# A change to a kernel

A Trainium2 kernel in raw Bass. Each change is traced through the code before it is run; then its result is given, and at the end why.

## The inputs

From the reference program:

~~~python
D_MODEL = 1024
BATCH = 1
SEQ = 1024
DEPTH = 1
HEAD_DIM = 64
ATTN_HEADS = 8
ATTN_W = ATTN_HEADS * HEAD_DIM
CONV_W = 256
MEM_HEADS = 4
MEM_W = MEM_HEADS * HEAD_DIM
MIX_W = ATTN_W + CONV_W + MEM_W
N_MEM = 256
DILATED_PATTERNS = ((128, 1), (512, 4), (2048, 16))
ROPE_THETA = 500000.0
ROT_DIM = HEAD_DIM // 4
CONV_K = 31
FFN_CONV_K = 3
D_FF = 2816
IN_COLS = 3 * ATTN_W + 2 * CONV_W + MEM_W
SPLITS = (ATTN_W, 2 * ATTN_W, 3 * ATTN_W, 3 * ATTN_W + 2 * CONV_W)
NORM_EPS = 1e-6
NEG_INF = -1e30
GRID_W = 64
CTX_LEN = 256
ROPE_THETA_2 = 10000.0
F32 = jnp.float32
A_HEADS = 4
A_QK = HEAD_DIM
A_V = 2 * HEAD_DIM
A_QBLOCK = 128
B_HEADS = 4
B_DK = HEAD_DIM // 2
B_DV = HEAD_DIM
B_GATE_RANK = 16
B_GATE_TAU = 16.0
B_CHUNK = 64
C_HEADS = 4
C_DH = HEAD_DIM
NA_ROWS = 8
NA_COLS = 16
A_WIDTH = A_HEADS * A_V
B_WIDTH = B_HEADS * B_DV
C_WIDTH = C_HEADS * C_DH
MIX_WIDTH = A_WIDTH + B_WIDTH + C_WIDTH
IN_WIDTH = sum(IN_SIZES)
N_GROUPS = 4
EXPERTS_PER_GROUP = 8
TOP_K = 2
def setup_inputs(seed=0):
    out = dict(first_inputs(seed))
    for name, value in second_inputs(seed + 1).items():
        if name != "x":
            out[name + "_2"] = value
    return out
def setup_inputs(seed=0):
    import zlib
    import numpy as np
    out = dict(_drawn_inputs(seed))
    spreads = {}
    factors = {'mix_norm_g': 5.757,
     'mem_norm_g': 8.0,
     'q_norm_g': 8.0,
     'k_norm_g': 8.0,
     'mq_norm_g': 8.0,
     'mk_norm_g': 8.0,
     'conv_dw_b': 4.134,
     'conv_ln_g': 5.199,
     'conv_ln_b': 6.263,
     'ffn_norm_g': 3.53,
     'ffn_dw_b': 3.458,
     'b_mod_2': 2.802,
     'norm1_g_2': 8.0,
     'norm2_g_2': 5.651,
     'diff_lambda_2': 4.728,
     'diff_sub_g_2': 43.133,
     'gla_w_decay_2': 3.892,
     'gla_b_decay_2': 8.0,
     'gla_norm_g_2': 8.0,
     'na_rel_bias_2': 64.0,
     'b_router_group_2': 8.0,
     'b_router_expert_2': 27.761,
     'final_g_2': 8.823}
    for name, (base, spread) in spreads.items():
        noise = np.random.default_rng([zlib.crc32(name.encode()), seed]).standard_normal(out[name].shape)
        drawn = base * np.exp(spread * noise) if base else spread * noise
        out[name] = jnp.asarray(drawn.astype(out[name].dtype))
    for name, factor in factors.items():
        out[name] = (out[name] * factor).astype(out[name].dtype)
    return out
~~~

## The kernel

This version passes the check below. Parts that the changes do not touch are left out, as marked.

~~~python
from contextlib import ExitStack
import numpy as np
import concourse.bass as bass
from concourse import mybir
F32 = mybir.dt.float32
I32 = mybir.dt.int32
U32 = mybir.dt.uint32
U8 = mybir.dt.uint8
ACT = mybir.ActivationFunctionType
ALU = mybir.AluOpType
AX = mybir.AxisListType
P = 128
T = 1024
# ... lines 14 to 16 left out
NCTX = 256
FF = 2816
KF = FF // P
BANK = 512
EPS = 1e-6
NEG = -1e30
SCALE = 64.0 ** -0.5
class Phase:
    def __init__(self, nc, tag):
        self.nc, self.tag, self.ctx, self.sems = nc, tag, ExitStack(), []
# ... lines 27 to 32 left out
    def sb(self, name, shape, dt=F32):
        return self.ctx.enter_context(self.nc.sbuf_tensor(f"{self.tag}_{name}", shape, dt))
    def ps(self, name, shape, dt=F32):
        return self.ctx.enter_context(self.nc.psum_tensor(f"{self.tag}_{name}", shape, dt))
    def sem(self, name):
        self.sems.append(self.nc.alloc_semaphore(f"{self.tag}_{name}"))
        return self.sems[-1]
class Steps:
    def __init__(self, eng, sem):
        self.eng, self.sem, self.n, self.i, self.k = eng, sem, 0, None, 0
    def enter(self, i, per):
        self.i, self.per, self.k = i, per, 0
# ... lines 45 to 47 left out
    def done(self, ins):
        ins.then_inc(self.sem, 1)
        if self.i is None:
            self.n += 1
            self.eng.wait_ge(self.sem, self.n)
        else:
            self.k += 1
            self.eng.wait_ge(self.sem, self.i * self.per + (self.n + self.k))
def chunks(n, size=BANK):
    return [(a, min(size, n - a)) for a in range(0, n, size)]
# ... lines 58 to 62 left out
    def __init__(self, nc, sb, tag, w_dram, K, count, first=0):
        self.dram, self.K, self.count, self.first = w_dram, K, count, first
        self.R = 4 if K <= KD else 2
# ... lines 66 to 70 left out
    def start(self, sp):
        for u in range(min(self.R, self.count)):
            self.load(sp, 0, u)
class Loads:
    def __init__(self, copies, weights=None):
        self.copies, self.weights = copies, weights
    def start(self, sp):
        if self.weights:
            self.weights.start(sp)
        for dst, src, sem in self.copies:
            sp.dma_start(dst, src).then_inc(sem, 16)
def head_norm(nc, tag, cst, x, gain, blk=64, eps_rows=None, gate=None, ahead=None):
    tiles = x.shape[1]
    per = P // blk
    window = cst[f"window{blk}"]
    at_ = (window.shape[1] - per) // 2
    with Phase(nc, tag) as ph:
        sq = ph.sb("sq", [P, 2, T])
        rows = ph.sb("rows", [P, tiles, TT, per])
        wide = ph.sb("wide", [P, 2, T])
        sums = ph.ps("sums", [P, tiles, BANK])
# ... lines 92 to 98 left out
        with nc.Block() as block:
            if ahead:
                @block.sync
                def _(sp):
                    ahead.start(sp)
# ... lines 104 to 139 left out
            def _(dve):
# ... lines 141 to 149 left out
                def widen(i):
                    dve.wait_ge(rooted, i + 1)
                    V.reciprocal(flat(rows, i), flat(rows, i)).then_inc(inverted, 1)
# ... lines 153 to 155 left out
                    V.tensor_copy(wide[:, i % 2, :].rearrange("p (t h n) -> p t h n", t=TT, h=per), rows[:, i].unsqueeze(
                        3).broadcast_to([P, TT, per, blk])).then_inc(widened, 1)
# ... lines 158 to 169 left out
                    if i:
                        widen(i - 1)
                    if i >= 2:
                        finish(i - 2)
# ... lines 174 to 191 stand in the diff
        groups = [[(u, x) for u in range(2) for x in range(seen)]]
    else:
        groups = [[(u, x) for x in range(a, min(a + 4, seen))] for u in range(2) for a in range(0, seen, 4)]
    ng = len(groups)
    heads = 1 if diff is not None else 2
    with Phase(nc, tag) as ph:
        if scratch is None:
            prob = ph.sb("prob", [P, NP, 2, NS])
        else:
# ... lines 201 to 207 stand in the diff
        mixing = ph.sb("mixing", [P, I, 2])
        if packed:
            s_ps = ph.ps("s_ps", [P, 5, BANK])[:].rearrange("p a n -> p (a n)").rearrange("p (s u n) -> p s u n", s=1, u=2)
        else:
            s_ps = ph.ps("s_ps", [P, SB, 2, wide])
        x_ps = ph.ps("x_ps", [P, 3 if packed else 4, BANK])
# ... lines 214 to 260 stand in the diff
                            pe.wait_ge(half_done, i + 1)
                        mm = nc.tensor.matmul(s_ps[:, i % SB, u, o:o + w], q[r, m, t * P:(t + 1) * P],
                                              keys[s][0][r, m, a:a + w], start=True, stop=True)
                        if packed and u == 0 and o == T:
                            mm.then_inc(half_done, 1)
                    mm.then_inc(s_ready, 1)
                def turn(i):
                    for g, group in enumerate(groups):
                        j = i * ng + g
                        if g == 0 or (diff is None and group[0][0] != groups[g - 1][0][0]):
                            pe.wait_ge(d_ready, i + 1 if diff is not None else 2 * i + group[-1][0] + 1)
                        if j >= 2:
                            pe.wait_ge(t_free, j - 1)
# ... lines 274 to 276 left out
                        mm.then_inc(t_ready, 1)
                def values(j, part=0, of=1):
                    m = j // 2
                    if part == 0:
# ... lines 281 to 303 stand in the diff
                scores(1)
                for i in range(I):
                    if i + 2 < I:
                        scores(i + 2)
                    if PT == 2 and i >= 4:
                        values(i // 4 - 1, i % 4, 4)
                        turn(i)
                        continue
                    if i % 4 == 0 and i:
                        values(i // 4 - 1)
                    turn(i)
# ... lines 315 to 323 stand in the diff
                    nc.scalar.activation(p, p, ACT.Exp, bias=negm[:, i, u:u + 1], scale=-1.0,
                                         accum_out=den[:, i, u:u + 1]).then_inc(p_ready, 1)
                def keep(i, g):
                    t, j = i % tiles, i * ng + g
# ... lines 328 to 346 stand in the diff
                    for g in range(ng):
                        keep(i, g)
            @block.vector
            def _(dve):
                st = Steps(dve, step)
                V = nc.vector
                def top(i, u):
                    m, t = i // tiles, i % tiles
                    if u == 0:
                        dve.wait_ge(s_ready, i + 1)
                        if i >= NP:
# ... lines 358 to 368 stand in the diff
                    if diff is None:
                        for u in range(2):
                            dve.wait_ge(p_ready, 2 * i + u + 1)
                            st.done(V.reciprocal(mixing[:, i, u:u + 1], den[:, i, u:u + 1]))
                            V.tensor_scalar(prob[:, a, u, :], prob[:, a, u, :], mixing[:, i, u:u + 1], None,
                                            ALU.mult).then_inc(d_ready, 1)
                    else:
                        dve.wait_ge(p_ready, 2 * i + 2)
# ... lines 377 to 379 left out
                        V.scalar_tensor_tensor(out=prob[:, a, 0, :], in0=prob[:, a, 1, :], scalar=mixing[:, i, 1:2],
                                               in1=prob[:, a, 0, :], op0=ALU.mult, op1=ALU.add).then_inc(d_ready, 1)
                def result(j):
                    dve.wait_ge(o_ready, j + 1)
                    V.tensor_copy(out[:, j // 2, j % 2 * BANK:j % 2 * BANK + BANK], o_banks[j % PO]).then_inc(o_free, 1)
# ... lines 385 to 397 left out
def dilated_attention(nc, cst, pairs, q, k, v, vc, vc_in, bias, bias_in):
    out = q
    tiles = T // P
    I = pairs * tiles
    NP, PT = 3, 2
    parts = ([("class", c, x) for x in range(2) for c in range(4)] + [("near", t, t % tiles) for t in range(5)])
    with Phase(nc, "a1") as ph:
        prob = ph.sb("prob", [P, NP, 2, 4 * P])
        probT = ph.sb("probT", [P, PT, 2, 4, 4 * P])
        ends = ph.sb("ends", [P, pairs, P])
        negm, den, mixing = (ph.sb(s, [P, I, 2]) for s in ("negm", "den", "mixing"))
        s_ps = ph.ps("s_ps", [P, 2, 2, BANK])
        t_ps = ph.ps("t_ps", [P, 2, BANK])
        o_ps = ph.ps("o_ps", [P, 2, BANK])
        joined, s_ready, max_ready, p_ready, scaled = (ph.sem(s) for s in (
            "joined", "s_ready", "max_ready", "p_ready", "scaled"))
        t_ready, t_free, o_ready, o_free, step = (ph.sem(s) for s in ("t_ready", "t_free", "o_ready", "o_free", "step"))
# ... lines 415 to 419 left out
        with nc.Block() as block:
# ... lines 421 to 486 left out
                def exps(i, u):
                    act.wait_ge(max_ready, 2 * i + u + 1)
                    p = prob[:, i % NP, u, :]
                    nc.scalar.activation(p, p, ACT.Exp, bias=negm[:, i, u:u + 1], scale=-1.0,
                                         accum_out=den[:, i, u:u + 1]).then_inc(p_ready, 1)
                def keep(i, u):
                    if i % 4 == 0 and i // 4 >= PT and u == 0:
                        act.wait_ge(o_ready, i // 4 - PT + 1)
                    act.wait_ge(t_ready, 2 * i + u + 1)
                    nc.scalar.activation(probT[:, i // 4 % PT, u, i % 4, :], t_ps[:, u, :], ACT.Copy).then_inc(t_free, 1)
# ... lines 497 to 507 left out
            def _(dve):
# ... lines 509 to 523 left out
                def scale(i):
                    for u in range(2):
                        dve.wait_ge(p_ready, 2 * i + u + 1)
                        st.done(V.reciprocal(mixing[:, i, u:u + 1], den[:, i, u:u + 1]))
                        p = prob[:, i % NP, u, :]
                        V.tensor_scalar(p, p, mixing[:, i, u:u + 1], None, ALU.mult).then_inc(scaled, 1)
                def result(j):
                    m, half = j // 2, j % 2
                    dve.wait_ge(o_ready, j + 1)
# ... lines 533 to 540 left out
                    ins.then_inc(o_free, 1)
                dve.wait_ge(bias_in, 16)
# ... lines 543 to 545 left out
                for i in range(I):
                    scale(i)
                    if i + 2 < I:
                        top(i + 2, 0)
                        top(i + 2, 1)
# ... lines 551 to 579 stand in the diff
    tiles = [("p", c) for c in order] + [("km", 0), ("km", 1), ("vm", 0), ("vm", 1)] + [("v", t) for t in range(TT)]
    J = {name: j for j, name in enumerate(tiles)}
    wide_items = ["rstd", "mean", "q0", "mrstd", "var", "q1", "q2", "q3", "k0", "k1", "k2", "k3", "m0", "m1", "km"]
    S_no = {name: j for j, name in enumerate(wide_items)}
# ... lines 584 to 586 left out
    with Phase(nc, tag) as ph:
        R = 3
# ... lines 589 to 601 left out
        heads = ph.sb("heads", [40, 8, 64])
        cos, sin = ph.sb("cos", [P, T]), ph.sb("sin", [P, T])
        acc = ph.ps("acc", [P, 2, T])
        S = ph.ps("S", [P, T])
        M = ph.ps("M", [P, T])
        posi = proj[:, 10, :].bitcast(I32)
        ang, turns, red = proj[:, 11, :], proj[:, 12, :], proj[:, 13, :]
        window, most = cst["window64"], 18
# ... lines 610 to 617 left out
        x_squared, sum_added, scaled, tile_done, dve_kept, act_kept, S_ready, S_free, M_ready, M_free = (ph.sem(s) for s in (
            "x_squared", "sum_added", "scaled", "tile_done", "dve_kept", "act_kept", "S_ready", "S_free", "M_ready", "M_free"))
# ... lines 620 to 622 left out
        squared, summed, rooted, inverted, heads_ready, step = (ph.sem(s) for s in (
            "squared", "summed", "rooted", "inverted", "heads_ready", "step"))
# ... lines 625 to 919 left out
                def keep(j):
                    kind, c = tiles[j]
                    dve.wait_ge(tile_done, j + 1)
                    if kind == "p":
                        V.tensor_tensor(proj[:, c, :], acc[:, j % 2, :], rstd[:], ALU.mult).then_inc(dve_kept, 1)
                    else:
                        V.tensor_tensor(km[:, c, :], acc[:, j % 2, 0:NMEM], mrstd[:], ALU.mult).then_inc(dve_kept, 1)
# ... lines 927 to 1000 left out
                    ins = V.tensor_copy(heads[g:g + 8], cst["ident"][g:g + 8, g:g + 8].unsqueeze(2).broadcast_to([8, 8, 64]))
# ... lines 1002 to 1004 left out
                V.tensor_tensor(diag[:], cst["ident"].unsqueeze(1).broadcast_to([P, TT, P]),
                                tok[:].unsqueeze(2).broadcast_to([P, TT, P]), ALU.mult).then_inc(tok_ready, 1)
# ... lines 1007 to 1037 left out
                V.tensor_tensor(diag[:, 0:2, :], cst["ident"].unsqueeze(1).broadcast_to([P, 2, P]),
                                mtok[:].unsqueeze(2).broadcast_to([P, 2, P]), ALU.mult).then_inc(mtok_ready, 1)
# ... lines 1040 to 1085 left out
        low = V[:, KF * P:KF * P + 4 * T].rearrange("p (k t) -> p k t", k=4)
# ... lines 1087 to 1108 left out
        done, dve_kept, act_kept, scaled, squared, sum_added, tok_ready, tok_inverted, rstd_ready, step = (ph.sem(s) for s in (
            "done", "dve_kept", "act_kept", "scaled", "squared", "sum_added", "tok_ready", "tok_inverted", "rstd_ready", "step"))
# ... lines 1111 to 1118 left out
        def slot(x):
            return ring[:, pos[x] % 4, :]
# ... lines 1121 to 1264 left out
                V_.tensor_tensor(diag, cst["ident"].unsqueeze(1).broadcast_to([P, TT, P]),
                                 tok[:].unsqueeze(2).broadcast_to([P, TT, P]), ALU.mult).then_inc(tok_inverted, 1)
# ... lines 1267 to 1329 left out
    pairs = [(10, 11), (0, 1), (2, 3), (4, 5), (12, 13), (14, 15), (6, 16)]
    M = len(pairs)
    order = [8, 9] + [c for pair in pairs for c in pair] + [LOW]
    rows = [(0, t) for t in range(TR)] + [(1, t) for t in (TT, TT + 1)] + [(1, t) for t in range(TT)]
# ... lines 1334 to 1343 left out
    def place(c):
        return {8: 0, 9: 1, LOW: 0}[c] if c in (8, 9, LOW) else next(
            2 * ((m + 1) % 2) + pair.index(c) for m, pair in enumerate(pairs) if c in pair)
# ... lines 1347 to 1350 left out
        early = ph.sb("early", [P, 4, T])
# ... lines 1352 to 1364 left out
        spare = hidden[:, KF - 1, BANK:T]
# ... lines 1366 to 1374 left out
        d_ready = [down_ready, ph.sem("d_ready1")]
# ... lines 1376 to 1380 left out
        done, dve_kept, act_kept, c_done, multiplied, summed, squared, sum_added, step = (ph.sem(s) for s in (
            "done", "dve_kept", "act_kept", "c_done", "multiplied", "summed", "squared", "sum_added", "step"))
        prod_done, sum_kept, tsum_ready, wsum_ready = (ph.sem(s) for s in ("prod_done", "sum_kept", "tsum_ready", "wsum_ready"))
        tok_ready, tok_root, tok_inverted, spread, scaled, normed = (ph.sem(s) for s in (
            "tok_ready", "tok_root", "tok_inverted", "spread", "scaled", "normed"))
# ... lines 1386 to 1691 left out
                    V_.tensor_tensor(diag[:, 4 * x:4 * x + 4, :], cst["ident"].unsqueeze(1).broadcast_to([P, 4, P]),
                                     t.unsqueeze(2).broadcast_to([P, 4, P]), ALU.mult).then_inc(tok_inverted, 1)
# ... lines 1694 to 1760 left out
                    def of(j):
                        dve.wait_ge(prod_done, pos["s", m, j] + 1)
                        return bank(("s", m, j))
# ... lines 1764 to 1773 left out
                def turn(y):
                    c = turned[y]
                    dve.wait_ge(swapped[y % 2], 16 * 8 * (y // 2 + 1))
                    V_.tensor_tensor(pr[:, c, :], pr[:, c, :], cos, ALU.mult)
                    st.done(V_.tensor_tensor(partner[:, y % 2, :], partner[:, y % 2, :], sin, ALU.mult))
                    st.done(V_.tensor_tensor(pr[:, c, :], pr[:, c, :], partner[:, y % 2, :], ALU.add))
                    dve.sem_inc(swap_free, 1)
# ... lines 1781 to 1785 left out
                V_.tensor_tensor(cdiag, cst["ident"].unsqueeze(1).broadcast_to([P, 2, P]),
                                 ctok[:].unsqueeze(2).broadcast_to([P, 2, P]), ALU.mult).then_inc(tok_inverted, 1)
# ... lines 1788 to 1804 left out
        step, prod_ready, sum_ready, exp_ready, ready = (ph.sem(s) for s in (
            "step", "prod_ready", "sum_ready", "exp_ready", "ready"))
        with nc.Block() as block:
            @block.scalar
            def _(act):
                act.wait_ge(sum_ready, 1)
                nc.scalar.activation(lam[:], sum_ps[:], ACT.Exp).then_inc(exp_ready, 1)
            @block.tensor
            def _(pe):
                pe.wait_ge(prod_ready, 1)
                nc.tensor.matmul(sum_ps[:], cst["ones"], lam[:], start=True, stop=True).then_inc(sum_ready, 1)
# ... lines 1816 to 1821 left out
                nc.vector.tensor_scalar(sub_g, vecs["sub_g"], 0.8, None, ALU.mult)
# ... lines 1823 to 1830 left out
TT = T // P
# ... lines 1832 to 1839 left out
    C = T // P
    N = len(GLA_HALVES)
    chunk = "p (c t) -> p c t"
    q, k, kc = pr[:, 14, :], pr[:, 6, :], pc[:, 6, :]
    low, low_c = pr[:, 7, :], pc[:, 7, :]
# ... lines 1845 to 1849 left out
        pairs = [V[:, x * 2 * T:(x + 1) * 2 * T].rearrange("p (a t) -> p a t", a=2) for x in range(3)]
# ... lines 1851 to 1855 left out
        sums = ph.sb("sums", [P, 2, W])
        S = ph.sb("S", [P, 2, C, 4 * 64])
# ... lines 1858 to 1861 left out
        ps = ph.ps("ps", [P, 8, BANK])
# ... lines 1863 to 1869 left out
        place = (0, 1, 2, 3, 0, 2, 3, 0)
# ... lines 1871 to 1874 left out
        z_ready, read, log_ready, step, own = (ph.sem(s) for s in ("z_ready", "read", "log_ready", "step", "own"))
        scaled, args, powers, weighed, keys_ready, turned, kT_ready, decays, qe_ready = (ph.sem(s) for s in (
            "scaled", "args", "powers", "weighed", "keys_ready", "turned", "kT_ready", "decays", "qe_ready"))
# ... lines 1878 to 2375 left out
            def _(pool):
                pool.wait_ge(ids_kept, 1)
                for u in range(NR):
                    pool.wait_ge(row_stored[u], 16 * len(range(u, TT, NR)))
                pool.indirect_dma_start(xb[0:BR, 0, :], None, h2_dram,
                                        bass.IndirectOffsetOnAxis(ap=r["ids"][0:BR, 0:1], axis=0)).then_inc(x_ready[0], 16)
# ... lines 2382 to 2567 left out
                def turn(i, u):
                    pe.wait_ge(x_ready[u], i * 16 + 16)
                    pe.wait_ge(xT_ready, i * 2 + (u + 1))
                    for k in range(KD):
                        mm = nc.tensor.transpose(x_ps[:, k, 0:BR], xb[0:BR, u, k * P:(k + 1) * P], cst["ident"][0:BR, 0:BR])
                    mm.then_inc(turned, 1)
# ... lines 2574 to 2700 left out
def combine(nc, tag, cst, r, y_dram, h, out):
    NF, NX, NS = 3, 3, 4
    with Phase(nc, tag) as ph:
# ... lines 2704 to 2714 left out
        with nc.Block() as block:
            @block.gpsimd
            def _(pool):
                for t in range(TT):
                    if t >= NF:
                        pool.wait_ge(mixed, t - NF + 1)
                    for a in range(2):
                        pool.indirect_dma_start(f[:, t % NF, a, :], None, y_dram,
                                                bass.IndirectOffsetOnAxis(ap=r["slot"][:, a, t:t + 1], axis=0)
                                                ).then_inc(got[t % NF], 16)
# ... lines 2725 to 2775 left out
            def _(act):
                for t in range(TT):
                    act.wait_ge(mixed, t + 1)
                    nc.scalar.activation(sq[:], x[:, t % NX, :], ACT.Square, accum_out=ss[:, t:t + 1]).then_inc(squared, 1)
                    act.wait_ge(squared, t + 1)
                    nc.scalar.activation(rms[:, t:t + 1], ss[:, t:t + 1], ACT.Sqrt, bias=cst["eps"],
                                         scale=1.0 / D).then_inc(rooted, 1)
            @block.sync
            def _(sp):
                for t in range(TT):
                    sp.wait_ge(finished, t + 1)
                    sp.dma_start(out[t * P:(t + 1) * P, :], x[:, t % NX, :]).then_inc(stored[t % NX], 16)
                for u in range(NX):
                    sp.wait_ge(stored[u], 16 * len(range(u, TT, NX)))
def second_block(nc, din, cst, vecs, h, mod, neg_lam, sub_g, pr, pc, v2, vr, o2_first):
    with ExitStack() as ctx:
# ... lines 2792 to 2810 stand in the diff
            return outer.enter_context(nc.sbuf_tensor(name, shape, dt))
        h2_dram = nc.dram_tensor("h2_dram", (T, D), F32).ap()
        slot, gates = keep("slot", [P, 2, TT], I32), keep("gates", [P, 2, TT])
        blk, ids = keep("blk", [P, NB], I32), keep("ids", [P, NBI], I32)
        count, first_expert = keep("count", [P, 2], I32), keep("first_expert", [P, 1], I32)
        g4, top = keep("g4", [P, TT, 4]), keep("top", [P, TT])
# ... lines 2817 to 2820 left out
        u_ready = [nc.alloc_semaphore("u_ready0"), nc.alloc_semaphore("u_ready1")]
        x_ready = [nc.alloc_semaphore("x_ready0"), nc.alloc_semaphore("x_ready1")]
        with nc.sbuf_tensor("wb", [P, KD, 2 * P], F32) as wb:
# ... lines 2824 to 2831 left out
def constants():
# ... lines 2833 to 2843 left out
    near = logs((abs(near_keys - 64 - (4 * r + c)) <= 64).astype(int))
# ... lines 2845 to 2847 left out
    far_wrap = strided(4 * (near_keys - (240 + r) % 256))
    dilated = np.concatenate([near, far, near_wrap, far_wrap], axis=1)
    t = np.arange(T)
    inv2 = (np.float32(10000.0) ** (-np.arange(16, dtype=f) / np.float32(16))).astype(f)
# ... lines 2852 to 2867 stand in the diff
             "before": before, "freq": freq, "eps": np.full((P, 1), EPS, f), "one": np.ones((P, 1), f), "zero": np.zeros((P, 1), f),
             "heads32": np.kron(np.eye(4), np.ones((32, 1))).astype(f),
# ... lines 2870 to 2876 stand in the diff
        def sb(name, shape, dt=F32):
            return ctx.enter_context(nc.sbuf_tensor(name, shape, dt))
        width = sum(a.shape[1] for a in small.values())
# ... lines 2880 to 2890 left out
        y_dram = nc.dram_tensor("y_dram", (NB * BR, T), F32).ap()
        h_dram = nc.dram_tensor("h_dram", (P, KD, T), F32).ap()
        y_filled, x_back, h_back, down_ready = (nc.alloc_semaphore(x) for x in ("y_filled", "x_back", "h_back", "down_ready"))
# ... lines 2894 to 2896 left out
        with ExitStack() as stack:
            def inner(name, shape, dt=F32):
                return stack.enter_context(nc.sbuf_tensor(name, shape, dt))
# ... lines 2900 to 2907 left out
            with nc.sbuf_tensor("dil", [P, 1216], F32) as dil, nc.sbuf_tensor("vc", [P, 4, 2, BANK], F32) as vc, \
# ... lines 2909 to 2911 left out
                    def _(sp):
                        sp.dma_start(dil[:], din["dilated"]).then_inc(dil_in, 16)
                        for s in range(4):
                            for c in range(4):
                                sp.dma_start(vc[32 * s:32 * s + 32, c], v[c:P:4, s:TT:4, :]).then_inc(vc_in, 16)
                        sp.dma_start(y_dram.rearrange("(b p) n -> p b n", p=P),
                                     din["cos2"].unsqueeze(1).to_broadcast([P, NB * BR // P, T])).then_inc(y_filled, 16)
# ... lines 2919 to 2980 left out
def more(x, d, v, tables, col, wtiles, wrows):
# ... lines 2982 to 2994 left out
    for i in range(2):
        dec[16 * i:16 * i + 16, i] = x["gla_w_decay_2"][0, i]
    d["w_dec"] = np.concatenate([dec] * 4, axis=0)
# ... lines 2998 to 3008 stand in the diff
    lam[0:64] = x["diff_lambda_2"][0].T
    d["final_row"] = x["final_g_2"]
    d["c"] = np.concatenate([x["c_2"][0], x["c_ctx_2"]])
# ... lines 3012 to 3017 left out
def kernel(**inputs):
# ... lines 3019 to 3022 left out
    din = {k: nc.dram_tensor(f"in_{k}", a.shape, mybir.dt.from_np(a.dtype), kind="ExternalInput").ap()
# ... lines 3024 to 3029 left out
~~~

## The check

Each version is built for the chip and then run in the instruction-level simulator with its race detector on. The run must end, and the outputs must be finite and agree with the reference within bounds. A version can fail by a data race, a semaphore race, a deadlock, NaN or inf, wrong values, a read of memory that it has not written, or a refusal by the build. The simulator fills memory that was never written with NaN and refuses most reads of bytes that still belong to an earlier tile. The race detector takes semaphore waits and drains, with what follows from them, as order. Queue order serves between TensorE's matmuls and transposes, except in the row-tile case below; on another engine it does not order a compute instruction's write after an earlier compute instruction's read, whatever the distance. It also counts as data races, when nothing orders them, two engines on one PSUM bank and 32-partition quadrant, reads included; two matmuls from different row tiles of one tiling mode into one bank and quadrant; and two Pool instructions in which different Q7 cores both read or both write the same 16 partitions, the cores being counted from each operand's start partition. A wait on an engine's compute instruction covers its earlier compute instructions. Most reads of SBUF or PSUM bytes last written under another tensor's name are refused, padding included.

## Change 1, to the kernel above

~~~diff
--- before.py
+++ after.py
@@ -174,18 +174,17 @@
                 widen(tiles - 1)
                 for i in range(max(tiles - 2, 0), tiles):
                     finish(i)
-def attention(nc, tag, cst, pairs, q, keys, v, KT, bias=None, diff=None, window=None, scratch=None, ahead=None, scale_q=False):
+def attention(nc, tag, cst, pairs, q, keys, v, KT, diff=None, scratch=None, ahead=None):
     out = q
     tiles = T // P
     I = pairs * tiles
     nk = sum(n for _, n in keys)
-    seen = KT if window is None else len(window[0])
+    seen = KT
     NS = seen * P
     wide = -(-NS // BANK) * BANK
     SB = 2 if wide == BANK else 1
     NP = 3
     packed = diff is not None
-    slots = seen if window is None else seen + 1
     if diff is not None:
         groups = [[(0, x) for x in range(a, min(a + 4, seen))] for a in range(0, seen, 4)]
     elif seen <= 2:
@@ -201,7 +200,7 @@
             spare = scratch[:].rearrange("p a b -> p (a b)")
             prob = spare[:, 0:NP * 2 * NS].rearrange("p (a u n) -> p a u n", a=NP, u=2)
         PT = 2 if diff is not None else 1
-        probT = ph.sb("probT", [P, PT, heads, slots, BANK])
+        probT = ph.sb("probT", [P, PT, heads, seen, BANK])
         probT = [probT[:, b] for b in range(PT)]
         negm = ph.sb("negm", [P, I, 2])
         den = diff[1] if diff is not None else ph.sb("den", [P, I, 2])
@@ -214,47 +213,25 @@
         t_banks = [x_ps[:, 0, :], x_ps[:, 1, :]]
         o_banks = [x_ps[:, 2, :]] if packed else [x_ps[:, 2, :], x_ps[:, 3, :]]
         PO = len(o_banks)
-        scaled_q, s_ready, max_ready, p_ready, d_ready = (ph.sem(s) for s in (
-            "scaled_q", "s_ready", "max_ready", "p_ready", "d_ready"))
+        s_ready, max_ready, p_ready, d_ready = (ph.sem(s) for s in ("s_ready", "max_ready", "p_ready", "d_ready"))
         t_ready, t_free, o_ready, o_free, step = (ph.sem(s) for s in ("t_ready", "t_free", "o_ready", "o_free", "step"))
-        bias_ready = ph.sem("bias_ready") if window is not None else None
         half_done = ph.sem("half_done") if packed else None
-        def first_tile(j):
-            return min(window[t][0] for t in range(j % 2 * 4, j % 2 * 4 + 4))
-        def slot(t, x):
-            if window is None:
-                return x
-            return window[t][x] - first_tile(t // 4) if x < seen - 2 else x + 1
         with nc.Block() as block:
             if ahead:
                 @block.sync
                 def _(sp):
                     ahead.start(sp)
-            if window is not None:
-                @block.gpsimd
-                def _(pool):
-                    bias[0](pool, bias_ready, max_ready)
             @block.tensor
             def _(pe):
                 def scores(i):
                     m, t = i // tiles, i % tiles
-                    if t == 0 and scale_q:
-                        pe.wait_ge(scaled_q, m + 1)
                     if i >= SB:
                         pe.wait_ge(max_ready, 2 * (i - SB + 1))
                     if packed:
                         runs = [(0, 1, T, 0, NCTX), (1, 0, 256, 256, BANK), (0, 0, 0, 0, BANK), (1, 0, 768, 768, 256),
                                 (0, 0, BANK, BANK, BANK), (1, 1, T, 0, NCTX), (1, 0, 0, 0, 256)]
                     else:
-                        if window is None:
-                            parts = [(0, a, a, w) for a, w in chunks(keys[0][1])]
-                        else:
-                            k0, nw = window[t][0] * P, (seen - 2) * P
-                            parts = [(0, a, k0 + a, w) for a, w in chunks(nw)]
-                        if len(keys) > 1:
-                            at_ = NS - keys[1][1]
-                            parts += [(1, at_, 0, min(keys[1][1], BANK - at_ % BANK))]
-                        runs = [(u, s, o, a, w) for s, o, a, w in parts for u in range(2)]
+                        runs = [(u, 0, a, a, w) for a, w in chunks(keys[0][1]) for u in range(2)]
                     for u, s, o, a, w in runs:
                         r = slice(64 * u, 64 * u + 64)
                         if packed and u and o == 0:
@@ -281,23 +258,14 @@
                         pe.wait_ge(t_free, (4 * j + 4) * ng)
                         if j >= PO:
                             pe.wait_ge(o_free, j - PO + 1)
-                    if window is None:
-                        parts = [(x, x, 0, BANK) for x in range(seen)]
-                    else:
-                        own = range(j % 2 * 4, j % 2 * 4 + 4)
-                        parts = [(seen - 1, KT - 2, 0, BANK), (seen, KT - 1, 0, BANK)]
-                        for kt in range(first_tile(j), first_tile(j) + 6):
-                            mine = [t for t in own if window[t][0] <= kt <= window[t][seen - 3]]
-                            parts.append((kt - first_tile(j), kt, (mine[0] - own[0]) * P, len(mine) * P))
                     o = o_banks[j % PO]
-                    for y, (x, kt, a, w) in enumerate(parts):
-                        if not part * len(parts) <= y * of < (part + 1) * len(parts):
+                    for x in range(seen):
+                        if not part * seen <= x * of < (part + 1) * seen:
                             continue
                         for u in range(heads):
                             M = P // heads
-                            mm = nc.tensor.matmul(o[M * u:M * u + M, a:a + w], v[:, kt, m * P + M * u:m * P + M * u + M],
-                                                  probT[j % PT][:, u, x, a:a + w], start=(y == 0),
-                                                  stop=(y == len(parts) - 1))
+                            mm = nc.tensor.matmul(o[M * u:M * u + M, :], v[:, x, m * P + M * u:m * P + M * u + M],
+                                                  probT[j % PT][:, u, x, :], start=(x == 0), stop=(x == seen - 1))
                     if part == of - 1:
                         mm.then_inc(o_ready, 1)
                 scores(0)
@@ -315,9 +283,6 @@
                 values(I // 4 - 1)
             @block.scalar
             def _(act):
-                def prepare(m):
-                    if scale_q:
-                        nc.scalar.activation(q[:, m, :], q[:, m, :], ACT.Copy, scale=-SCALE).then_inc(scaled_q, 1)
                 def exps(i, u):
                     act.wait_ge(max_ready, 2 * i + u + 1)
                     p = prob[:, i % NP, u, :]
@@ -328,19 +293,16 @@
                     if i % 4 == 0 and i // 4 >= PT and g == 0:
                         act.wait_ge(o_ready, i // 4 - PT + 1)
                     act.wait_ge(t_ready, j + 1)
-                    to = [(u, slot(t, x)) for u, x in groups[g]]
+                    to = groups[g]
                     cuts = [y for y in range(len(to) + 1) if y in (0, len(to)) or to[y][1] != to[y - 1][1] + 1]
                     for a, b in zip(cuts, cuts[1:]):
                         ins = nc.scalar.activation(
                             probT[i // 4 % PT][:, to[a][0], to[a][1]:to[a][1] + b - a, t % 4 * P:(t % 4 + 1) * P],
                             t_banks[j % 2][:, a * P:b * P].rearrange("p (x n) -> p x n", n=P), ACT.Copy)
                     ins.then_inc(t_free, 1)
-                prepare(0)
                 for u in range(2):
                     exps(0, u)
                 for i in range(I):
-                    if i % tiles == 3 and i // tiles + 1 < pairs:
-                        prepare(i // tiles + 1)
                     if i + 1 < I:
                         exps(i + 1, 0)
                         exps(i + 1, 1)
@@ -358,11 +320,7 @@
                             dve.wait_ge(t_ready, (i - NP + 1) * ng)
                     s = s_ps[:, i % SB, u, 0:NS]
                     p, low = prob[:, i % NP, u, :], negm[:, i, u:u + 1]
-                    if bias is not None:
-                        b = bias[1](dve, bias_ready, m, u, t)
-                        ins = V.tensor_tensor_reduce(p, s, b, 1.0, 3.0e38, ALU.add, ALU.min, low)
-                    else:
-                        ins = V.tensor_scalar(p, s, 1.0 if diff is None else -SCALE, 3.0e38, ALU.mult, ALU.min, accum_out=low)
+                    ins = V.tensor_scalar(p, s, 1.0 if diff is None else -SCALE, 3.0e38, ALU.mult, ALU.min, accum_out=low)
                     ins.then_inc(max_ready, 1)
                 def mix(i):
                     a = i % NP
@@ -551,29 +509,176 @@
                     if i % 4 == 3 and i >= 4:
                         result(i // 4 - 1)
                 result(I // 4 - 1)
-def near_biases(near, tab, made, near_in):
-    classes = [(0, 8, 0), (1, 6, 0), (2, 4, 1), (6, 2, 2), (7, 0, 2)]
-    first = [c[0] for c in classes]
-    def of(t):
-        return max(x for x in range(5) if first[x] <= t)
-    def combine(pool, bias_ready, max_ready):
-        nc = pool.bass
-        pool.wait_ge(near_in, 32)
-        nc.gpsimd.memset(made[:, :, :, 640:896], 0.0)
-        for m in range(2):
-            for c, (t, d0, mask) in enumerate(classes):
-                n = m * 5 + c
-                if n >= 2:
-                    until = (n - 2) // 5 * 8 + (first + [8])[(n - 2) % 5 + 1]
-                    pool.wait_ge(max_ready, 2 * until)
+def near_attention(nc, din, cst, q, k, kx, v, vn, bias, bias_in, vn_in, scratch, ahead):
+    out = q
+    pairs, tiles = 2, T // P
+    I = pairs * tiles
+    NP, PT, NK = 3, 2, 5 * P
+    first_key = (0, 8, 24, 32)
+    parts = [("ctx", 3, 0)] + [("near", c, x) for c in range(4) for x in range(3)] + [("ctx", 4, 1)]
+    with Phase(nc, "an") as ph:
+        prob = scratch[:, 0:NP * 2 * NK].rearrange("p (a u n) -> p a u n", a=NP, u=2)
+        qn = scratch[:, NP * 2 * NK:NP * 2 * NK + pairs * T].rearrange("p (m r c n) -> p m r c n", m=pairs, r=2, c=4)
+        probT = ph.sb("probT", [P, PT, 2, 4, NK])
+        negm, den, mixing = (ph.sb(x, [P, I, 2]) for x in ("negm", "den", "mixing"))
+        s_ps = ph.ps("s_ps", [P, 5 * BANK])[:].rearrange("p (u b n) -> p u b n", u=2, b=2)
+        t_ps = ph.ps("t_ps", [P, 2, BANK])
+        o_ps = ph.ps("o_ps", [P, BANK])
+        cleared, placed_q, s_ready, max_ready, negated, p_ready, scaled = (ph.sem(x) for x in (
+            "cleared", "placed_q", "s_ready", "max_ready", "negated", "p_ready", "scaled"))
+        t_ready, t_free, o_ready, o_free, step = (ph.sem(x) for x in ("t_ready", "t_free", "o_ready", "o_free", "step"))
+        groups = [[(0, x) for x in range(4)], [(1, x) for x in range(4)], [(0, 4), (1, 4)]]
+        with nc.Block() as block:
+            @block.sync
+            def _(sp):
+                ahead.start(sp)
+                for i in range(3, I):
+                    sp.wait_ge(max_ready, 2 * (i - 2))
+                    sp.dma_start(bias[:, i % 3, :, 0:3 * P], din["near"][i].rearrange("p (u n) -> p u n", u=2)).then_inc(
+                        bias_in[i % 3], 16)
+            @block.gpsimd
+            def _(pool):
+                for b in range(3):
+                    nc.gpsimd.memset(bias[:, b, :, 3 * P:5 * P], 0.0).then_inc(cleared, 1)
+            @block.tensor
+            def _(pe):
+                def scores(i):
+                    m, t = i // tiles, i % tiles
+                    R, C = t // 4, t % 4
+                    if C == 0:
+                        pe.wait_ge(placed_q, i // 4 + 1)
+                    if i >= 2:
+                        pe.wait_ge(max_ready, 2 * (i - 1))
+                    def runs(u):
+                        base = NK * (2 * u + i % 2)
+                        cuts = [0] + [x for x in range(P, NK, P) if x == 3 * P or (base + x) % BANK == 0] + [NK]
+                        return list(zip(cuts, cuts[1:]))
+                    both = [(u, a, b) for u in range(2) for a, b in runs(u)]
+                    both.sort(key=lambda x: (x[1], x[0]))
+                    for u, a, b in both:
+                        r = slice(64 * u, 64 * u + 64)
+                        if a < 3 * P:
+                            keys = k[r, m, :].rearrange("p (r c) -> p r c", c=64)[
+                                :, 4 * R + a // 32:4 * R + b // 32, first_key[C]:first_key[C] + 32]
+                        else:
+                            keys = kx[r, m, a - 3 * P:b - 3 * P]
+                        mm = nc.tensor.matmul(s_ps[:, u, i % 2, a:b], qn[r, m, R, C, :], keys, start=True, stop=True)
+                        if a == max(x[1] for x in both if x[0] == u):
+                            mm.then_inc(s_ready, 1)
+                def turn(i):
+                    for g, group in enumerate(groups):
+                        j = 3 * i + g
+                        if g < 2:
+                            pe.wait_ge(scaled, 2 * i + g + 1)
+                        if j >= 2:
+                            pe.wait_ge(t_free, j - 1)
+                        for y, (u, x) in enumerate(group):
+                            mm = nc.tensor.transpose(t_ps[:, j % 2, y * P:(y + 1) * P], prob[:, i % NP, u, x * P:(x + 1) * P],
+                                                     cst["ident"])
+                        mm.then_inc(t_ready, 1)
+                def values(j, part=0, of=1):
+                    m, R = j // 2, j % 2
+                    if part == 0:
+                        pe.wait_ge(t_free, 12 * j + 12)
+                        if j == 0:
+                            pe.wait_ge(vn_in, 16 * 16)
+                        if j >= 1:
+                            pe.wait_ge(o_free, j)
+                    for y, (kind, a, b) in enumerate(parts):
+                        if not part * len(parts) <= y * of < (part + 1) * len(parts):
+                            continue
+                        for u in range(2):
+                            o, f = o_ps[64 * u:64 * u + 64, :], slice(m * P + 64 * u, m * P + 64 * u + 64)
+                            if kind == "ctx":
+                                lhsT, rhs = v[:, TT + b, f], probT[:, j % PT, u, :, a * P:(a + 1) * P]
+                            else:
+                                lhsT = vn[:, 4 * (a // 2) + R + b, 256 * (a % 2) + f.start:256 * (a % 2) + f.stop]
+                                rhs = probT[:, j % PT, u, a, b * P:(b + 1) * P]
+                                o = o[:, a * P:(a + 1) * P]
+                            mm = nc.tensor.matmul(o, lhsT, rhs, start=(y == 0), stop=(y == len(parts) - 1))
+                    if part == of - 1:
+                        mm.then_inc(o_ready, 1)
+                scores(0)
+                scores(1)
+                for i in range(I):
+                    if i + 2 < I:
+                        scores(i + 2)
+                    if i >= 4:
+                        values(i // 4 - 1, i % 4, 4)
+                    turn(i)
+                values(I // 4 - 1)
+            @block.scalar
+            def _(act):
+                def place(m, R):
+                    nc.scalar.activation(qn[:, m, R].rearrange("p c (a b) -> p c a b", b=16),
+                                         q[:, m, R * BANK:(R + 1) * BANK].rearrange("p (a c b) -> p c a b", c=4, b=16),
+                                         ACT.Copy, scale=SCALE).then_inc(placed_q, 1)
+                def exps(i, u):
+                    act.wait_ge(negated, i + 1)
+                    p = prob[:, i % NP, u, :]
+                    nc.scalar.activation(p, p, ACT.Exp, bias=negm[:, i, u:u + 1],
+                                         accum_out=den[:, i, u:u + 1]).then_inc(p_ready, 1)
+                def keep(i, g):
+                    if i % 4 == 0 and i // 4 >= PT and g == 0:
+                        act.wait_ge(o_ready, i // 4 - PT + 1)
+                    act.wait_ge(t_ready, 3 * i + g + 1)
+                    b = i // 4 % PT
+                    if g < 2:
+                        ins = nc.scalar.activation(probT[:, b, g, i % 4, 0:4 * P], t_ps[:, (3 * i + g) % 2, :], ACT.Copy)
+                    else:
+                        ins = nc.scalar.activation(probT[:, b, :, i % 4, 4 * P:5 * P],
+                                                   t_ps[:, (3 * i + g) % 2, 0:2 * P].rearrange("p (u n) -> p u n", u=2), ACT.Copy)
+                    ins.then_inc(t_free, 1)
+                for m in range(pairs):
+                    for R in range(2):
+                        place(m, R)
                 for u in range(2):
-                    nc.gpsimd.tensor_tensor(made[:, n % 2, u, 0:640], near[:, mask, :],
-                                            tab[:, m * 2 + u, d0 * 64:d0 * 64 + 640], ALU.subtract).then_inc(bias_ready, 1)
-    def use(dve, bias_ready, m, u, t):
-        n = m * 5 + of(t)
-        dve.wait_ge(bias_ready, 2 * n + u + 1)
-        return made[:, n % 2, u, :]
-    return combine, use
+                    exps(0, u)
+                for i in range(I):
+                    if i + 1 < I:
+                        exps(i + 1, 0)
+                        exps(i + 1, 1)
+                    for g in range(3):
+                        keep(i, g)
+            @block.vector
+            def _(dve):
+                st = Steps(dve, step)
+                V = nc.vector
+                def top(i, u):
+                    if u == 0:
+                        dve.wait_ge(bias_in[i % 3], 16 * (i // 3 + 1))
+                        dve.wait_ge(s_ready, 2 * i + 2)
+                        if i < 3:
+                            dve.wait_ge(cleared, i + 1)
+                        if i >= NP:
+                            dve.wait_ge(t_ready, 3 * (i - NP + 1))
+                    V.tensor_tensor_reduce(prob[:, i % NP, u, :], s_ps[:, u, i % 2, :], bias[:, i % 3, u, :], 1.0, -3.0e38,
+                                           ALU.add, ALU.max, negm[:, i, u:u + 1]).then_inc(max_ready, 1)
+                    if u == 1:
+                        dve.wait_ge(max_ready, 2 * i + 2)
+                        V.tensor_scalar(negm[:, i, :], negm[:, i, :], -1.0, None, ALU.mult).then_inc(negated, 1)
+                def scale(i):
+                    for u in range(2):
+                        dve.wait_ge(p_ready, 2 * i + u + 1)
+                        st.done(V.reciprocal(mixing[:, i, u:u + 1], den[:, i, u:u + 1]))
+                        p = prob[:, i % NP, u, :]
+                        V.tensor_scalar(p, p, mixing[:, i, u:u + 1], None, ALU.mult).then_inc(scaled, 1)
+                def result(j):
+                    m, R = j // 2, j % 2
+                    dve.wait_ge(o_ready, j + 1)
+                    V.tensor_copy(out[:, m, R * BANK:(R + 1) * BANK].rearrange("p (a c b) -> p c a b", c=4, b=16),
+                                  o_ps[:].rearrange("p (c a b) -> p c a b", c=4, b=16)).then_inc(o_free, 1)
+                for i in range(2):
+                    for u in range(2):
+                        top(i, u)
+                for i in range(I):
+                    scale(i)
+                    if i + 2 < I:
+                        top(i + 2, 0)
+                        top(i + 2, 1)
+                    if i % 4 == 3 and i >= 4:
+                        result(i // 4 - 1)
+                result(I // 4 - 1)
 def front(nc, din, cst, pack, vec, vecs, n, proj, conv, km, v, vm, spare):
     tag = "f1"
     order = [0, 2, 1, 3] + list(range(4, 14))
@@ -2792,19 +2897,21 @@
             def sb(name, shape, dt=F32):
                 return ctx.enter_context(nc.sbuf_tensor(name, shape, dt))
             diff_den = sb("diff_den", [P, 4 * TT, 2])
-            with nc.semaphore("near_in") as near_in:
-                attention(nc, "ad", cst, 4, pr[:, 8:12, :], [(pr[:, 0:4, :], T), (pc[:, 0:4, :], NCTX)], v2[:, :, 0:512],
-                          TT + 2, diff=(neg_lam[:], diff_den), scratch=h)
-                tab = sb("tab", [P, 4, 18 * 64])
-                spare = h[:].rearrange("p a b -> p (a b)")
-                near = spare[:, 3 * 2 * 896:3 * 2 * 896 + 3 * 640].rearrange("p (a n) -> p a n", a=3)
-                made = pr[:, 0:4, :].rearrange("p a b -> p (a b)")[:, 0:4 * 896].rearrange("p (a u n) -> p a u n", a=2, u=2)
-                tables = Loads([(near, din["near"], near_in), (tab[:], din["rpb"], near_in)])
-                head_norm(nc, "hs", cst, pr[:, 8:12, :], sub_g, blk=P, eps_rows=diff_den[:, :, 0], ahead=tables)
-                window = [[min(max(2 * t - 4, 0), 6) // 2 + x for x in range(5)] + [TT, TT + 1] for t in range(TT)]
-                attention(nc, "an", cst, 2, pr[:, 12:14, :], [(pr[:, 4:6, :], T), (pc[:, 4:6, :], NCTX)],
-                          v2[:, :, 512:768], TT + 2, bias=near_biases(near, tab, made, near_in), window=window, scratch=h,
-                          scale_q=True, ahead=o2_first)
+            attention(nc, "ad", cst, 4, pr[:, 8:12, :], [(pr[:, 0:4, :], T), (pc[:, 0:4, :], NCTX)], v2[:, :, 0:512],
+                      TT + 2, diff=(neg_lam[:], diff_den), scratch=h)
+            bias_in = [ctx.enter_context(nc.semaphore(f"near_in{b}")) for b in range(3)]
+            vn_in = ctx.enter_context(nc.semaphore("vn_in"))
+            bias = pr[:, 0:4, :].rearrange("p a b -> p (a b)")[:, 0:3 * 10 * P].rearrange("p (a u n) -> p a u n", a=3, u=2)
+            vn = v2[:, 0:TT, 0:512]
+            early = [(bias[:, i, :, 0:3 * P], din["near"][i].rearrange("p (u n) -> p u n", u=2), bias_in[i]) for i in range(3)]
+            for c, col in enumerate((0, 8, 24, 32)):
+                for s in range(4):
+                    a = 64 * (s % 2) + col
+                    early.append((vn[32 * s:32 * s + 32, c // 2 * 4:c // 2 * 4 + 4, c % 2 * 256:c % 2 * 256 + 256],
+                                  v2[a:a + 32, s // 2:TT:2, 512:768], vn_in))
+            head_norm(nc, "hs", cst, pr[:, 8:12, :], sub_g, blk=P, eps_rows=diff_den[:, :, 0], ahead=Loads(early))
+            near_attention(nc, din, cst, pr[:, 12:14, :], pr[:, 4:6, :], pc[:, 4:6, :], v2[:, :, 512:768], vn, bias, bias_in, vn_in,
+                           h[:].rearrange("p a b -> p (a b)"), o2_first)
 def experts_block(nc, din, cst, vecs, h, h_dram, mod, a2, big, pc, vr, V, w_o2, dec_in, y_dram, y_filled, out, stack):
     with ExitStack() as outer:
         def keep(name, shape, dt=F32):
@@ -2852,16 +2959,6 @@
     ang_r, ang_c = (t // 64).astype(f)[:, None] * inv2, (t % 64).astype(f)[:, None] * inv2
     cos2 = np.tile(np.concatenate([np.cos(ang_r)] * 2 + [np.cos(ang_c)] * 2, axis=1).T, (2, 1)).astype(f)
     sin2 = np.tile(np.concatenate([-np.sin(ang_r), np.sin(ang_r), -np.sin(ang_c), np.sin(ang_c)], axis=1).T, (2, 1)).astype(f)
-    p = np.arange(P)
-    near = np.zeros((P, 8, 10, 64), f)
-    for q in range(8):
-        r, base = 2 * q + p // 64, min(max(2 * q - 4, 0), 6)
-        r0 = np.clip(r - 4, 0, 8)
-        c0 = np.clip(p % 64 - 8, 0, 48)
-        kr, kc = base + np.arange(10), np.arange(64)
-        rows = (kr[None] >= r0[:, None]) & (kr[None] < r0[:, None] + 8)
-        colm = (kc[None] >= c0[:, None]) & (kc[None] < c0[:, None] + 16)
-        near[:, q] = np.where(rows[:, :, None] & colm[:, None, :], 0, -NEG)
     window64, window128 = np.zeros((P, 38), f), np.zeros((P, 7), f)
     window64[0:64, 18] = window64[64:, 19] = window128[:, 3] = 1
     small = {"ones": np.ones((P, P), f), "ident": ident, "window64": window64, "window128": window128,
@@ -2870,7 +2967,7 @@
              "index": np.tile(np.arange(E_, dtype=f) - 1024, (P, 1)),
              "block": np.tile(np.arange(NB, dtype=f), (P, 1)), "lane": np.tile(np.arange(P, dtype=f), (P, 1)),
              "token": (np.arange(P)[:, None] + P * np.arange(TT)[None, :]).astype(f)}
-    return small, {"dilated": dilated, "cos2": cos2, "sin2": sin2, "near": near.reshape(P, 8 * 640)}
+    return small, {"dilated": dilated, "cos2": cos2, "sin2": sin2}
 def program(nc, din, out, upto=99):
     small, tables = constants()
     with ExitStack() as ctx:
@@ -2998,11 +3095,18 @@
     i, j = np.arange(P)[:, None], np.arange(P)[None, :]
     d["gla_masks"] = np.stack([((i // (2 * m_) == j // (2 * m_)) & (i // m_ != j // m_)).astype(np.uint8) for m_ in GLA_HALVES],
                               axis=1)
-    d["cos2"], d["sin2"], d["near"] = tables["cos2"], tables["sin2"], tables["near"].reshape(P, TT, 640)[:, [0, 2, 6]]
-    p = np.arange(P)
-    dr = np.clip(np.arange(18)[None, :] - p[:, None] // 64 - 1, 0, 14)
-    dc = np.clip(np.arange(64)[None, :] - p[:, None] % 64 + 15, 0, 30)
-    d["rpb"] = x["na_rel_bias_2"][0][:, dr[:, :, None], dc[:, None, :]].transpose(1, 0, 2, 3).reshape(P, 4, 18 * 64)
+    d["cos2"], d["sin2"] = tables["cos2"], tables["sin2"]
+    p, y = np.arange(P)[:, None], np.arange(3 * P)[None, :]
+    near = np.full((4, TT, P, 3 * P), NEG, w.dtype)
+    for t in range(TT):
+        row, c = 8 * (t // 4) + p // 16, 16 * (t % 4) + p % 16
+        key_row, key_col = 4 * (t // 4) + y // 32, (0, 8, 24, 32)[t % 4] + y % 32
+        row0, col0 = np.clip(row - 4, 0, 8), np.clip(c - 8, 0, 48)
+        seen = (key_row >= row0) & (key_row < row0 + 8) & (key_col >= col0) & (key_col < col0 + 16)
+        dr, dc = np.where(seen, key_row - row + 7, 0), np.where(seen, key_col - c + 15, 0)
+        for i in range(4):
+            near[i, t][seen] = x["na_rel_bias_2"][0, i][dr, dc][seen]
+    d["near"] = near.reshape(2, 2, TT, P, 3 * P).transpose(0, 2, 3, 1, 4).reshape(2 * TT, P, 6 * P)
     d["w_route"] = wrows(np.concatenate([x["w_router_group_2"][0], x["w_router_expert_2"][0]], axis=1))
     d["w_eup"], d["w_edown"] = x["w_expert_up_2"][0], x["w_expert_down_2"][0]
     lam = np.zeros((P, 4), w.dtype)
~~~

### Trace

1. Hunks in order.
- `attention`: loses `bias`, `window`, `scale_q`, `slots`, sems `scaled_q` and `bias_ready`, the Pool block and `prepare`; `runs`, `values`, `keep`, `top` keep the window-free path.
- `near_biases` gives way to `near_attention`: `prob` and `qn` in `h`; `probT` [P,2,2,4,640]; PSUM `s_ps` 5 banks, `t_ps` 2, `o_ps` 1; new sems `cleared`, `placed_q`, `negated`.
- `second_block`: `bias` in `pr[:, 0:4]`, `vn` in `v2[:, 0:8, 0:512]`, sems `bias_in[0..2]` and `vn_in`, 3 + 16 early DMAs; `tab` removed.
- `constants` and `more`: the host builds `d["near"]` [16,128,768].

2. Simplified `attention`. With `window is None`, `slot(t, x)` was x and `parts` was `(x, x, 0, BANK)`, so `keep` and `values` are unchanged. The dropped branch `len(keys) > 1` mattered for the unpacked call "an", which is removed. Whether the remaining unpacked caller passed `scale_q` or two key sets lies in lines left out. The waits removed are those on `scaled_q`, `bias_ready` and `near_in`, together with their producers.

3. Space. PSUM: 5+2+1 = 8 banks, exactly full. `prob` 3·2·640 = 3840 plus `qn` 2048 = 5888 floats in `h`; call "ad" already uses 3·2·1280 = 7680. `bias` takes 3840 of 4096 floats. `probT` is 2·2·4·640·4 = 40960 B, against the old 1·2·8·512·4 = 32768 B plus `tab` 18432 B, so SBUF use falls.

4. Score banks. 2560 floats as (u, b, n = 640); `base = NK * (2 * u + i % 2)`.
- u0 b0: 0–639; cuts 0, 384, 512, 640; banks 0, 0, 1.
- u0 b1: 640–1279; cuts 0, 384, 640 (1024 is a boundary); banks 1, 2.
- u1 b0: 1280–1919; cuts 0, 256, 384, 640; banks 2, 3, 3.
- u1 b1: 1920–2559; cuts 0, 128, 384, 640; banks 3, 4, 4.
No matmul crosses a bank. Each run is `start=True, stop=True`, so cleared written-bits cost nothing.

5. Row tiles on TensorE. u = 0 uses partitions 0–63 and u = 1 uses 64–127: different row tiles, each writing all 128 output partitions. Within one i the banks are disjoint: {0,1} against {2,3}, or {1,2} against {3,4}. Across i: does `scores(0)` u1 (1280–1535, bank 2) meet `scores(1)` u0 (1024–1279, bank 2)? They are issued back to back, `scores(0)` then `scores(1)`. For i = 1, C = 1 skips the `placed_q` wait and `i >= 2` is false, so no wait lies between them. The Trainium skill, "PSUM — Partial Sum Buffer", states that different row tiles may not use one bank at once and that software must synchronise them; the check gives no queue order across row tiles of one tiling mode in one bank and quadrant. Two unordered writes from different row tiles into bank 2 follow, on the first two trips.

6. TensorE writes against VectorE reads. `top(i, u)` reads `s_ps[:, u, i % 2, :]` after `dve.wait_ge(s_ready, 2 * i + 2)`. For i = 0 that is 2, which covers `scores(0)` only. `top(0, 0)` reads banks 0 and 1 (512–639). `scores(1)` writes u0 b1 at 640–1023, also bank 1, and waits for no `max_ready`. Is there any other order? VectorE's remaining waits are `bias_in[0] >= 16` and `cleared >= 1`, neither from TensorE. So a TensorE write and a VectorE read share bank 1 unordered; disjoint columns do not help, by the same page. `top(0, 1)` reads banks 2 and 3, both written by `scores(1)`.
Middle trip: `scores(6)` waits `max_ready >= 10`, which is top(0..4). `top(5)` reads slot 1 (banks 1, 2, 3, 4) while `scores(6)` writes slot 0 (banks 0, 1, 2, 3). `top(5)` is issued after `scale(3)` and nothing holds `scores(6)` behind it. Last trip: `scores(15)` waits 28, top(0..13), and races `top(14)`. The conflict recurs throughout.

7. `s_ready` count. One increment per u, on the run with the largest a (512 or 384 for u0, 384 for u1): two per i, matching `2 * i + 2`. A wait on that matmul covers the earlier ones.

8. Matmul operands. `keys` for a run [0,384) is rows 4R..4R+12 × 32 columns, a three-dimensional moving pattern of 384 elements; R = 1 ends at row 16 of 16. `first_key` 32 + 32 = 64 fits. In `values`, the context `rhs` is [128,4,128] against an output [64,512]; whether the builder accepts the differing rank is not in the printed lines. The `vn` index 4·1+1+2 = 7 fits.

9. Accumulation in `values`. y = 0 is a context part, 512 wide with `start`, on quadrants 0–1 (u0) or 2–3 (u1), so every column's bit is set before the 12 near parts add. With 14 parts and `of = 4`: part 0 takes y 0–3, part 1 y 4–6, part 2 y 7–10, part 3 y 11–13; all covered. `o_ps` reuse is closed by `pe.wait_ge(o_free, j)`.

10. `bias`. Columns 0–383 come by DMA, 384–639 by three Pool memsets on separate slots. These three write the same partitions from the same cores, since each starts at partition 0. Readers wait `cleared >= i + 1` and `bias_in[i % 3] >= 16 * (i // 3 + 1)`: i = 3 needs 32. Refill i = 3 waits `max_ready >= 2`, the end of top(0); i = 15 waits 26, the end of top(12), the last reader of slot 0. One DMA per semaphore is in flight.

11. `vn`. Sixteen DMAs, sources at columns 512–767 and destinations at 0–511, mutually disjoint; `pe.wait_ge(vn_in, 16 * 16)` takes the full count. Partition 32s+y of tile j holds key row 2(s//2+2j)+s%2 = 4j+s, matching `key_row = 4R + y // 32`. Ordering against call "ad" rests on the block ends, as for `bias`; the Phase exit is left out.

12. `qn` and `out`. All four `place` calls precede `exps(0, 0)`; `result(j)` overwrites `q` after `o_ready`, which follows `placed_q` through `scores` and through `t_free` from later ScalarE instructions. `negm` is negated after `dve.wait_ge(max_ready, 2 * i + 2)` and read after `negated >= i + 1`. Signs: max of s+bias, then exp(p − max); consistent with `scale=SCALE` and NEG fill.

13. `t_ps` and progress. j = 3i+g, bank j%2, reuse closed by `t_free >= j - 1`. `prob` reuse: top(3) waits `t_ready >= 3`, turn(0), which needs scale(0), issued earlier. `values(0)` at i = 4 waits `t_free >= 12`, keep(3), behind exps(4), needing top(4), needing `scores(4)` and turn(1), both issued before. `keep(8, 0)` waits `o_ready >= 1`, given at i = 7. `result(0)` at i = 7 precedes `values(1)`. No cycle appears.

14. Weighing. Steps 5 and 6 give unordered accesses to shared banks of `s_ps` by the detector's rules, independent of schedule, at the first two score tiles: row tile against row tile in bank 2, and TensorE against VectorE in banks 1, 2 and 3. A build refusal over operand shapes in step 8 would come earlier but is not shown by the printed lines. The forecast is a data race, a PSUM bank conflict.

Verdict before the run: it fails with a data race (chance of passing: 4 in 100).

### Result

The version failed with a data race.

~~~text
PsumBankConflict: PSUM bank conflict (core 0): PE WRITE(an_s_ps) and the earlier PE WRITE(an_s_ps) both use PSUM bank 2, partitions 0-31, and nothing orders them: the earlier instruction is PE instruction #3787 and engine PE is only synchronized with PE instructions through #3785. PSUM collision: two Tensor Engine matmuls from different row tiles (stationary operands at SBUF partitions 64 and 0, tiling mode 64x128) write the same PSUM bank quadrant (partitions 0-127 and 0-127) without ordering. The PE array runs different row tiles of one tiling mode concurrently; on trn2 this is NRT error 1004 (PSUM_COLLISION) at 4 or more fp32 columns per matmul and silently wrong sums at 1-2 columns.
Prior Instruction I-9842 :  PE Matmult out=[dt.float32@an_s_ps_set+1280:[[2560, 128], [1, 256]]] in=[dt.float32@big_set+1445888:[[22528, 64], [64, 8], [1, 32]], dt.float32@h_set+528128:[[8192, 64], [1, 128]]] start_tensor_calc=True stop_tensor_calc=True tile_size=(64, 128) tile_position=(64, 0) 
Current Instruction I-9850 :  PE Matmult out=[dt.float32@an_s_ps_set+1024:[[2560, 128], [1, 256]]] in=[dt.float32@big_set+18432:[[22528, 64], [1, 256]], dt.float32@h_set+3968:[[8192, 64], [1, 128]]] start_tensor_calc=True stop_tensor_calc=True tile_size=(64, 128) tile_position=(0, 0)  update:S[an_s_ready]++1
~~~

## Trying a fix

Trace step 5 holds: prior I-9842 (u = 1, `scores(0)`, offset 1280) and current I-9850 (u = 0, `scores(1)`, offset 1024) meet in bank 2. Step 6 also holds. The repair needs separate banks per row tile, refilled only after both `top` reads.

~~~diff
--- before.py
+++ after.py
@@ -522,5 +522,5 @@
         probT = ph.sb("probT", [P, PT, 2, 4, NK])
         negm, den, mixing = (ph.sb(x, [P, I, 2]) for x in ("negm", "den", "mixing"))
-        s_ps = ph.ps("s_ps", [P, 5 * BANK])[:].rearrange("p (u b n) -> p u b n", u=2, b=2)
+        s_ps = ph.ps("s_ps", [P, 2, 2 * BANK])
         t_ps = ph.ps("t_ps", [P, 2, BANK])
         o_ps = ph.ps("o_ps", [P, BANK])
@@ -548,8 +548,8 @@
                     if C == 0:
                         pe.wait_ge(placed_q, i // 4 + 1)
-                    if i >= 2:
-                        pe.wait_ge(max_ready, 2 * (i - 1))
+                    if i >= 1:
+                        pe.wait_ge(max_ready, 2 * i)
                     def runs(u):
-                        base = NK * (2 * u + i % 2)
+                        base = 2 * BANK * u
                         cuts = [0] + [x for x in range(P, NK, P) if x == 3 * P or (base + x) % BANK == 0] + [NK]
                         return list(zip(cuts, cuts[1:]))
@@ -563,5 +563,5 @@
                         else:
                             keys = kx[r, m, a - 3 * P:b - 3 * P]
-                        mm = nc.tensor.matmul(s_ps[:, u, i % 2, a:b], qn[r, m, R, C, :], keys, start=True, stop=True)
+                        mm = nc.tensor.matmul(s_ps[:, u, a:b], qn[r, m, R, C, :], keys, start=True, stop=True)
                         if a == max(x[1] for x in both if x[0] == u):
                             mm.then_inc(s_ready, 1)
@@ -653,5 +653,5 @@
                         if i >= NP:
                             dve.wait_ge(t_ready, 3 * (i - NP + 1))
-                    V.tensor_tensor_reduce(prob[:, i % NP, u, :], s_ps[:, u, i % 2, :], bias[:, i % 3, u, :], 1.0, -3.0e38,
+                    V.tensor_tensor_reduce(prob[:, i % NP, u, :], s_ps[:, u, 0:NK], bias[:, i % 3, u, :], 1.0, -3.0e38,
                                            ALU.add, ALU.max, negm[:, i, u:u + 1]).then_inc(max_ready, 1)
                     if u == 1:
~~~

Head 0 gets banks 0 and 1, head 1 banks 2 and 3, cut at 384 and 512. `scores(i)` waits for both reads of `top(i - 1)`, so neither TensorE nor VectorE meets an unordered access. PSUM falls to 7 banks. The tighter wait needs only `scale(i - 3)` and `turn(i - 4)`, issued earlier, so no cycle appears. A later fault, such as `o2_first` writing where `vn` lies or wrong values, may have been hidden. Chance of passing: 77 in 100.

The patched version passed the check.

The run confirms that `near_attention` passes with one slot per head; it was not run on a chip. It does not test the bank split and the wait separately. The patch cures the fault. It gives up the second score slot, so `scores(i + 1)` no longer overlaps `top(i)`, and u = 0 waits for `top(i - 1, 1)` too. "The repair needs separate banks per row tile, refilled only after both `top` reads" is too strict: a wait between the row tiles could also order writes to a shared bank, and with separate banks head u needs only `top(i - 1, u)` before its refill. "needs only `scale(i - 3)` and `turn(i - 4)`" is false: `top(10, 0)`, for one, also follows `result(0)`.

## Why change 1 failed

Software must synchronise different row tiles of one tiling mode that write one PSUM bank and quadrant; the Trainium skill, "PSUM — Partial Sum Buffer", states it. Before the change NS was 896, `wide` 1024 and `SB` 1: each head had two banks of its own, and each refill waited for both `top` reads.

By that page both collisions raise error 1004 on trn2 when the accesses overlap in time. Seven matmuls lie between the reported pair; no run shown here tells whether either overlap occurs on a chip.

The trace in hindsight. Step 5 decided it, and the bank table of step 4 recounts correctly.

Step 2 is false as a full list: "The waits removed are those on `scaled_q`, `bias_ready` and `near_in`" omits `pool.wait_ge(max_ready, 2 * until)`, which went with `near_biases`.

The TensorE-against-VectorE conflict of step 6 follows from the code, but no run reported it; the patched version does not have it.

The doubt of step 8 is settled: the version built and ran, so the operand ranks were accepted. Steps 2 and 11 rested on left-out lines, the remaining caller and the Phase exit; the patch does not touch that code, and the patched version passed, so it is cleared for the check.

To carry over. When PSUM slots are packed at a stride that is not a multiple of 512 floats, map every slot to its banks and 32-partition quadrants. For each bank and quadrant that two slots share, find the wait that orders matmuls of different row tiles of one tiling mode, and the wait that orders accesses by two engines, such as the writer of one slot and the reader of the other.
